# A change to a kernel

A Trainium2 kernel in raw Bass. Each change is traced through the code before it is run; then its result is given, and at the end why.

## The inputs

From the reference program:

~~~python
D_MODEL = 1024
BATCH = 1
SEQ = 1024
DEPTH = 1
DEC_BATCH = 8
DEC_SEQ = 8
PAST_LEN = 256
PAGE_SIZE = 128
D_MIX = D_MODEL
HEAD_DIM = 64
D_SB = D_MIX // 2
D_DIL = D_MIX - D_SB
N_HEADS_SB = D_SB // HEAD_DIM
N_HEADS_DIL = D_DIL // HEAD_DIM
DILATIONS = ((128, 1), (512, 4), (2048, 16))
MAX_WINDOW = 2048
Q_BLOCK = 128
NORM_EPS = 1e-6
SB_BIAS_INIT = -7.0
F32 = jnp.float32
kernel_name = 'hymba_stickbreak_dilated_alibi_step'
_drawn_inputs = setup_inputs
def setup_inputs(seed: int = 0) -> dict:
    key = jax.random.key(seed)
    ks = jax.random.split(key, 16)
    n_pages = PAST_LEN // PAGE_SIZE
    n_used = DEC_BATCH * n_pages
    n_pool = (5 * n_used + 3) // 4
    w_buf = min(MAX_WINDOW, PAST_LEN)
    nrm = lambda k, shp: jax.random.normal(k, shp, dtype=F32)
    page_table = jax.random.permutation(ks[0], n_pool)[:n_used].reshape(DEC_BATCH, n_pages).astype(jnp.int32)
    return {
        'x_prompt': nrm(ks[1], (BATCH, SEQ, D_MODEL)),
        'x_sample': nrm(ks[2], (DEC_BATCH, DEC_SEQ, D_MODEL)),
        'cache_k_sb': nrm(ks[3], (DEPTH, n_pool, PAGE_SIZE, N_HEADS_SB, HEAD_DIM)),
        'cache_v_sb': nrm(ks[4], (DEPTH, n_pool, PAGE_SIZE, N_HEADS_SB, HEAD_DIM)),
        'cache_k_dil': nrm(ks[5], (DEPTH, DEC_BATCH, w_buf, N_HEADS_DIL, HEAD_DIM)),
        'cache_v_dil': nrm(ks[6], (DEPTH, DEC_BATCH, w_buf, N_HEADS_DIL, HEAD_DIM)),
        'page_table': page_table,
        'pre_norm_w': 1.0 + 0.1 * nrm(ks[7], (DEPTH, D_MODEL)),
        'w_in': nrm(ks[8], (DEPTH, D_MODEL, 4 * D_SB + 4 * D_DIL)) * D_MODEL ** -0.5,
        'sb_bias': SB_BIAS_INIT + 0.1 * nrm(ks[13], (DEPTH, N_HEADS_SB)),
        'sb_norm_w': 1.0 + 0.1 * nrm(ks[9], (DEPTH, D_SB)),
        'dil_norm_w': 1.0 + 0.1 * nrm(ks[10], (DEPTH, D_DIL)),
        'w_out': nrm(ks[11], (DEPTH, D_MIX, D_MODEL)) * D_MIX ** -0.5,
        'post_norm_w': 1.0 + 0.1 * nrm(ks[12], (DEPTH, D_MODEL)),
    }
def setup_inputs(seed=0):
    import zlib
    import numpy as np
    out = dict(_drawn_inputs(seed))
    spreads = {}
    factors = {'sb_bias': 8.0}
    for name, (base, spread) in spreads.items():
        noise = np.random.default_rng([zlib.crc32(name.encode()), seed]).standard_normal(out[name].shape)
        drawn = base * np.exp(spread * noise) if base else spread * noise
        out[name] = __import__('jax').numpy.asarray(drawn.astype(out[name].dtype))
    for name, factor in factors.items():
        out[name] = (out[name] * factor).astype(out[name].dtype)
    return out
~~~

## The kernel

This version passes the check below. Parts that the changes do not touch are left out, as marked.

~~~python
import concourse.bass as bass
from concourse import mybir
from contextlib import ExitStack
F32 = mybir.dt.float32
F32R = mybir.dt.float32r
I32 = mybir.dt.int32
ACT = mybir.ActivationFunctionType
ALU = mybir.AluOpType
AX = mybir.AxisListType
P = 128
D = 1024
NK = D // P
HD = 64
NPAIR = 4
SEQ = 1024
NSAMP = 64
# ... lines 17 to 20 left out
SCALE = HD ** -0.5
FAR = 1e30
LINEAR = 40.0
# ... lines 24 to 26 left out
TILE_COL = {"Q": 0, "K": 512, "V": 1024, "G": 1536}
KINDS = list(TILE)
def _units(order):
    return [(g, k) for g in order for k in range(NK if g[0] in TILE else 1)]
UNITS = _units([("K", 0), ("K", 1), ("K", 2), ("Q", 0), ("Q", 1), ("Q", 2), ("V", 0), ("V", 1), ("TV", 0),
                ("V", 2), ("TV", 1), ("G", 0), ("TV", 2), ("G", 1), ("G", 2)])
for _group, _behind, _k in ((("M", 0), ("K", 0), 6), (("M", 1), ("K", 2), 4)):
    UNITS.insert(UNITS.index((_behind, _k)) + 1, (_group, 0))
UNITS_FIRST = [u for u in UNITS if u[0][0] != "M"]
FIRST_V = UNITS_FIRST.index((("V", 0), 0))
UNITS_LATE = [u for u in UNITS if u[0][0] != "G"]
UNITS_GATE = [u for u in UNITS if u[0][0] == "G"]
LAST_AT = {2: (("M", 0), 0), 6: (("M", 1), 0)}
def last_units(s):
    return UNITS_GATE[2 * s:2 * s + 2] + ([LAST_AT[s]] if s in LAST_AT else [])
def _order(units, small):
    out = []
    for u in units:
        if u and (u[0][0] not in TILE) == small and u[0] not in out:
            out.append(u[0])
    return out
BIG = _order(UNITS, False)
# ... lines 49 to 57 stand in the diff
STEP_END = {(h, g): STEPS.index((h, g, g)) + 1 for h in range(2) for g in range(4)}
FOLD_OF = [(0, 1), (1, 1), (0, 0), (1, 0)]
FOLD_END = [STEP_END[(h, 2 * c)] for h, c in FOLD_OF]
ROW_OFF = {}
_at = 0
for _h, _n in ((0, 6), (0, 7), (1, 6), (1, 7), (0, 3), (0, 2), (1, 3), (1, 2), (0, 1), (0, 0), (1, 1), (1, 0), (1, 5), (1, 4), (0, 5)):
    ROW_OFF[_h, _n] = _at
    _at += P * (_n + 1)
WORK_LEN = _at
ROW_OFF[0, 4] = ROW_OFF[0, 6]
FREE_AT = {(h, n): (-1, STEP_END[(h, n // 2)]) for h, n in ROWS}
FREE_AT[0, 4] = (0, STEP_END[(0, 3)])
FREE_AT[0, 6] = (-1, STEP_END[(0, 2)])
K_LOADS, V_LOADS = (16, 8), (17, 9)
STORED = (64 + 192 + 16, 64 + 16 + 32)
# ... lines 73 to 81 stand in the diff
    return [(off, r) for off in (0, 1) for r, at in enumerate(ROW_SLOT) if at + lag == s - NS * off]
# ... lines 83 to 88 stand in the diff
def unit_cost(u):
    if u is None:
        return 0.5
    (kind, j), _ = u
    if kind in TILE:
        return 3 * CHUNKS[j][2]
    return 2048 if kind == "M" else 800
# ... lines 96 to 102 stand in the diff
        if s >= 2 and (s % 2 == 0 or s == NS - 1):
            cost += 2 * step_columns(s // 2 - 1)
    return cost
def shares(units, first, haste=1.0):
    start = LEAD_FROM if first else 0
    own = [slot_cost(s, first) for s in range(start, NS)]
    costs = [unit_cost(u) for u in units]
    total, n, done, used, out = sum(own) + sum(costs), 0, 0.0, 0.0, []
    for x in range(len(own)):
        used += own[x]
        want = total * min(1.0, haste * (x + 1) / len(own)) - used
        begin = n
        while n < len(units) and (done + costs[n] / 2 <= want or x == len(own) - 1):
            done += costs[n]
            n += 1
        out.append(units[begin:n])
    return [[]] * start + out
SHARE = {"first": shares(UNITS_FIRST[FIRST_V:], True), "main": shares(UNITS, False), "late": shares(UNITS_LATE, False, 1.2), "last": [last_units(s) for s in range(NS)]}
def finished(units):
    return [u[0] for u in units if u and (u[0][0] not in TILE or u[1] == NK - 1)]
ENDED = {name: [finished(units) for units in share] for name, share in SHARE.items()}
# ... lines 124 to 132 left out
TURNS = {name: turn_order(name) for name in SHARE}
def big_no(ph, group):
    return NBIG * ph + BIG.index(group)
def small_no(ph, group):
    if isinstance(ph, int) and ph == 0:
        return SMALL_FIRST.index(group)
    if isinstance(ph, int) and ph >= 8:
        return NSMALL * 8 - 2 + 2 * (ph - 8) + group[1]
    return NSMALL * ph - 2 + SMALL.index(group)
def before(x, n):
    return isinstance(x, int) and x < n
def hymba_step(nc, x_prompt, x_sample, cache_k_sb, cache_v_sb, cache_k_dil, cache_v_dil, page_table,
               pre_norm_w, w_in, sb_bias, sb_norm_w, dil_norm_w, w_out, post_norm_w,
               c_square, c_prompt_table, c_sample_table, c_sample_mask,
               y_prompt, y_sample, k_sb_p, v_sb_p, k_sb_s, v_sb_s, k_dl_p, v_dl_p, k_dl_s, v_dl_s):
    stack = ExitStack()
    with stack:
        main = ExitStack()
        def sb(name, shape, dt=F32, ctx=stack):
            return ctx.enter_context(nc.sbuf_tensor(name, shape, dt))
        def sem(name):
            return stack.enter_context(nc.semaphore(name))
        gated = sb("gated", [P, 2, SEQ])
        samp = sb("samp", [P, 8, 3, NSAMP])
        consts = sb("consts", [P, 2, P])
        ident, head_mean = (consts[:, n, :] for n in range(2))
        bias_all = sb("bias_all", [P, 8])
        norm_w = sb("norm_w", [P, 8])
        eps_c = sb("eps_c", [P, 1])
        one_c = sb("one_c", [P, 1])
        pages = sb("pages", [1, 16], I32)
        small = sb("small", [P, 24])
        h_hi = sb("h_hi", [P, NK, TOK], F32R, main)
        h_lo = sb("h_lo", [P, NK, TOK], F32R, main)
        w_hi1 = sb("w_hi1", [P, NK, P], F32R, main)
        w_lo1 = sb("w_lo1", [P, NK, P], F32R, main)
        turn = sb("turn", [P, 2, 384], F32, main)
        w_raw = sb("w_raw", [P, 2, 4, P], F32, main)
        w_hi0 = sb("w_hi0", [P, NK, P], F32R, main)
        w_lo0 = sb("w_lo0", [P, NK, P], F32R, main)
        stage = sb("stage", [P, 2, 3, P], F32, main)
        q_hi0 = sb("q_hi0", [P, SEQ], F32R, main)
        q_lo0 = sb("q_lo0", [P, SEQ], F32R, main)
        k_hi0 = sb("k_hi0", [P, SEQ], F32R, main)
        k_lo0 = sb("k_lo0", [P, SEQ], F32R, main)
        v_st0 = sb("v_st0", [P, NBLK, 4, HD], F32R, main)
        q_hi1 = sb("q_hi1", [P, SEQ], F32R, main)
        q_lo1 = sb("q_lo1", [P, SEQ], F32R, main)
        k_hi1 = sb("k_hi1", [P, SEQ], F32R, main)
        k_lo1 = sb("k_lo1", [P, SEQ], F32R, main)
        v_st1 = sb("v_st1", [P, NBLK, 4, HD], F32R, main)
        w_hi, w_lo, v_st = (w_hi0, w_hi1), (w_lo0, w_lo1), (v_st0, v_st1)
        q_hi, q_lo, k_hi, k_lo = (q_hi0, q_hi1), (q_lo0, q_lo1), (k_hi0, k_hi1), (k_lo0, k_lo1)
        mask_t = sb("mask_t", [P, P], F32, main)
        work = sb("work", [P, WORK_LEN + 2048], F32, main)
        split = sb("split", [P, 2, 2, 512], F32R, main)
        head_t = sb("head_t", [P, SEQ], F32, main)
        mean_t = sb("mean_t", [P, 512], F32, main)
        tables = sb("tables", [P, 2, SEQ], F32, main)
# ... lines 192 to 227 left out
        ps = [stack.enter_context(nc.psum_tensor(n, s, F32)) for n, s in
              (("proj_bank", [P, 2, 512]), ("sc_bank", [P, 4, 512]), ("o_bank", [P, 2, 512]))]
        proj_bank, sc_bank, o_bank = ps
# ... lines 231 to 257 left out
        scored = sem("scored")
# ... lines 259 to 275 left out
        row_min = sem("row_min")
# ... lines 277 to 329 left out
        def row_tile(r):
            h, n = ROWS[r]
            return work[:, ROW_OFF[h, n]:ROW_OFF[h, n] + P * (n + 1)]
        def turn_bank(name, item, odd):
            return sc_bank[:, 2 + (TURNS[name].index(item) + odd) % 2, :]
# ... lines 335 to 352 left out
        def chunk_of(ph, j):
            c = 1 - j
            return slice(512 * c, 512 * c + 512)
        def mix(br, i):
            return bass.ds(i + 4 * br, 1) if not isinstance(i, int) else slice(i + 4 * br, i + 4 * br + 1)
        block = stack.enter_context(nc.Block())
        @block.sync
        def _(sp):
# ... lines 361 to 368 left out
            def store_rows(ph, br, i, kind, j):
                c0, n_p, _ = CHUNKS[j]
                nb = n_p // P
                if kind == "K":
                    sp.wait_ge(big_free, big_no(ph, ("K", j)) + 1)
                    hold(sp, "sp")
                    for x in range(4):
                        cols = bass.ds(i * P + 32 * x, 32)
                        own = stage[32 * x:32 * x + 32, j % 2].rearrange("p b c -> p (b c)")
                        dst = rows_p[br][0][c0:c0 + n_p, cols].rearrange("(b p) c -> p b c", p=32)
                        sp.dma_start(dst, own[:, 0:n_p].rearrange("p (b c) -> p b c", c=32)).then_inc(stage_out[j % 2], 16)
                        for a in range(2 if j == 2 else 0):
                            dst = rows_s[br][0][4 * a:4 * a + 4, :, cols]
# ... lines 382 to 386 left out
                cols = bass.ds(i * P, P)
                dst = rows_p[br][1][c0:c0 + n_p, cols].rearrange("(b p) c -> p b c", p=P)
                sp.dma_start(dst, stage[:, m % 2, 0:nb, :]).then_inc(stage_out[m % 2], 16)
                if j == 2:
                    dst = rows_s[br][1][:, :, cols]
# ... lines 392 to 398 left out
            def projection_traffic(ph, br, i, nxt):
                for kind, j in [u[0] for u in (UNITS_FIRST if isinstance(ph, int) and ph == 0 else UNITS)
                                if u[1] == (NK - 1 if u[0][0] in TILE else 0)]:
                    if kind in TILE and j == 0:
                        if TILE[kind] < 2:
                            load_tile(ph, br, i, KINDS[TILE[kind] + 2])
                            for c in range(2 if kind == "Q" and not before(ph, 2) else 0):
# ... lines 406 to 413 left out
            sp.dma_start(mask_t[:], c_square[:, 2, :]).then_inc(rows_in, 16)
# ... lines 415 to 438 left out
            def load_paged(i, kv):
                cols = slice(i * P, i * P + P)
                for n in range(16):
                    src = pool_rows[kv][bass.ds(page_of[n], 1), :, cols].rearrange("a p c -> (a p) c")
                    sp.dma_start((kc0, vc0)[kv][:, n, :], src).then_inc((k_in, v_in)[kv][0], 16)
            def load_windows(i, kv):
                cols = slice(i * P, i * P + P)
                for b in range(DB):
                    src = win_rows[kv][b, :, cols].rearrange("(g p) c -> p g c", p=P)
# ... lines 448 to 484 left out
            sp.wait_ge(copied, NPIECES * 7)
# ... lines 486 to 501 left out
            sp.wait_ge(copied, NPIECES * 8)
# ... lines 503 to 521 left out
            for half in range(2):
                cols = slice(512 * half, 512 * half + 512)
                sp.wait_ge(out_sum, 9 + half)
                sp.dma_start(ys[:, cols], m_out[0:NSAMP, 0, cols]).then_inc(y_out[0], 16)
# ... lines 526 to 529 left out
        def _(pe):
            mm = nc.tensor.matmul
            def project(ph, units, name, before_name=None, odd=0):
                for unit in units:
# ... lines 534 to 543 left out
                    bank = BIG.index((kind, j)) % 2
# ... lines 545 to 550 left out
                    o = proj_bank[:, bank, 0:n_all]
                    mm(o, w_hi[s][:, k, :], h_hi[:, k, c0:c0 + n_all], start=(k == 0), stop=False)
                    mm(o, w_hi[s][:, k, :], h_lo[:, k, c0:c0 + n_all], start=False, stop=False)
                    last = mm(o, w_lo[s][:, k, :], h_hi[:, k, c0:c0 + n_all], start=False, stop=(k == NK - 1))
                    if k == NK - 1:
                        last.then_inc(big_done, 1)
            def bank_free(ph, name, before_name, at):
                if at < 2:
                    if before_name is None:
                        return
                    ph, name, at = ph - 1, before_name, at + len(TURNS[before_name])
                what, j = TURNS[name][at - 2]
# ... lines 563 to 568 left out
            def small_group(ph, kind, j, name, before_name, odd=0):
                if name is None:
                    if j == 0:
                        pe.wait_ge(copied, NPIECES * 8)
                    else:
                        pe.wait_ge(low_set, NSTEPS * 8)
                    out = sc_bank[:, 3 * j, :]
                else:
                    bank_free(ph, name, before_name, TURNS[name].index((kind, j)))
                    out = turn_bank(name, (kind, j), odd)
                if kind == "M":
                    pe.wait_ge(squared, 2 * ph - 1 + j)
                    mm(out, head_mean, mean_t[:], start=True, stop=True).then_inc(small_done, 1)
# ... lines 582 to 585 left out
                for b in range(3):
                    rows = P if P * (b + 1) <= n_p else NSAMP
                    last = mm(out[0:rows, b * P:b * P + P], turn[:, m % 2, b * P:b * P + rows], ident,
                              start=True, stop=True, is_transpose=True)
                last.then_inc(small_done, 1)
            def turn_tokens(t, half):
                rows, n = (P if t < 8 else NSAMP), 2 * t + half
                pe.wait_ge(x_scaled, t + 1)
                if n >= 3:
                    pe.wait_ge(hl_set, n - 2)
                for b in range(4):
                    k = 4 * half + b
                    last = mm(sc_bank[:, n % 3, b * P:b * P + rows], x_in[t][0:rows, k * P:k * P + P],
                              ident[0:rows, 0:rows], start=True, stop=True, is_transpose=True)
                last.then_inc(x_turned, 1)
            pe.wait_ge(rows_in, 16 * 3)
            for t in range(9):
                j = t // 3
                if t % 3 == 0 and j > 0:
                    pe.wait_ge(hl_set, 6 * j)
                for half in range(2):
                    turn_tokens(t, half)
                    if j > 0:
                        n = 2 * (t % 3) + half
                        project(0, [(("K", j - 1), k) for k in range(n * NK // 6, (n + 1) * NK // 6)], "first")
            pe.wait_ge(hl_set, 18)
            project(0, [u for u in UNITS_FIRST[:FIRST_V] if u[0] not in (("K", 0), ("K", 1))], "first")
            def score(kind, i, p):
                a, br = phase_of(kind, i) - 1, 0 if kind == "sb" else 1
# ... lines 615 to 628 stand in the diff
                h, g, c = STEPS[k]
                if c == 0:
                    pe.wait_ge(probable, NROWS * (ph - 1) + max(ROWS.index((h, 2 * g)), ROWS.index((h, 2 * g + 1))) + 1)
                bank_free(ph, name, before_name, TURNS[name].index(("T", k)))
                bank = turn_bank(name, ("T", k), odd)
                for x in range(step_columns(k) // P):
                    kb, n = 2 * c + x // 2, 2 * g + x % 2
                    if c == g and x == 2:
                        n = 2 * g + 1
                    last = mm(bank[:, P * x:P * x + P], work[:, ROW_OFF[h, n] + P * kb:ROW_OFF[h, n] + P * kb + P], ident,
                              start=True, stop=True, is_transpose=True)
                last.then_inc(turned, 1)
            def values(ph, br, k):
                h, g, c = STEPS[k]
                a, half = ph - 1, g // 2
                f = FOLD_OF.index((h, half))
                if c == 0 and g % 2 == 1:
                    if k == 0:
                        pe.wait_ge(tv_set, 3 * a + 3)
                    if not (before(a, 1) and f < 2):
                        pe.wait_ge(folded, 4 * a + f)
                pe.wait_ge(low_set, NSTEPS * a + k + 1)
                for x in range(2):
                    st = v_st[br][:, 2 * c + x, 2 * h:2 * h + 2, :].rearrange("p a d -> p (a d)")
                    skip = P if c == g and x == 1 else 0
                    o = o_bank[:, f % 2, 256 * (g % 2) + skip:256 * (g % 2) + 256]
                    at = slice(256 * x, 256 * x + 256 - skip)
                    mm(o, st, a_hi[:, k % 2, at], start=(c == 0 and x == 0), stop=False, skip_group_check=True)
                    last = mm(o, st, a_lo[:, k % 2, at], start=False, stop=(c == g and x == 1), skip_group_check=True)
                last.then_inc(summed, 1)
            def turn_group(j, g, bank):
                for n in range(4 * g, 4 * g + 4):
                    last = mm(bank[:, (n % 4) * P:(n % 4) * P + P], kcs[j % 2][:, n, :], ident, start=True,
# ... lines 662 to 672 left out
            def sample_scores(j):
# ... lines 674 to 676 left out
                for r in range(2):
                    for x in range(4):
                        b, rows = 4 * r + x, slice(32 * x, 32 * x + 32)
                        mm(proj_bank[rows, r, 0:256], q_bd[:, b, :], kct[:, 2 * b:2 * b + 2, :], start=True, stop=True)
                    for x in range(4):
                        b, rows = 4 * r + x, slice(32 * x, 32 * x + 32)
                        last = mm(proj_bank[rows, r, 256:264], q_bd[:, b, :], samp[:, i + 4 * br, 1, b * DS:b * DS + DS],
                                  start=True, stop=True, skip_group_check=True)
                last.then_inc(s_pe, 1)
            def sample_turn(j):
# ... lines 687 to 690 left out
                for r in range(2):
                    for g in range(2):
                        mm(proj_bank[:, 0, (2 * r + g) * P:(2 * r + g) * P + P], zs[:, r, g * P:g * P + P], ident,
                           start=True, stop=True, is_transpose=True)
                for r in range(2):
                    last = mm(proj_bank[0:DS, 1, r * P:r * P + P], zs[:, r, 256:264], ident, start=True, stop=True, is_transpose=True)
                last.then_inc(s_pe, 1)
            def sample_values(j):
# ... lines 699 to 702 left out
                for r in range(2):
                    for g in range(3):
                        for x in range(4):
                            b, rows = 4 * r + x, slice(32 * x, 32 * x + 32)
                            w, v = (ut[:, 2 * r + g, rows], vcs[br][:, 2 * b + g, :]) if g < 2 else (un[:, r, rows], v_new[:, br, b, :])
                            last = mm(o_bank[rows, 0, r * P:r * P + P], w, v, start=(g == 0), stop=(g == 2), skip_group_check=True)
                last.then_inc(s_pe, 1)
            def sample_back(j):
                pe.wait_ge(s_dve, 6 * j + 5)
                for r in range(2):
                    last = mm(o_bank[:, 0, 256 + r * P:256 + r * P + P], ot[:, r, :], ident, start=True, stop=True, is_transpose=True)
                last.then_inc(s_pe, 1)
            def attention(kind, i, units, units_before, first=0, lead=True):
                ph, br = phase_of(kind, i), 0 if kind == "sb" else 1
                for s in range(first, NS):
# ... lines 718 to 723 left out
                    if first == 0 and s >= 2 and s % 2 == 0:
                        values(ph, br, s // 2 - 1)
# ... lines 726 to 729 left out
                if first == 0:
                    values(ph, br, NSTEPS - 1)
# ... lines 732 to 739 left out
            def output(b, first, end):
                for n in range(first, end):
                    half, e, p = n // 24, n % 24 // 3, n % 3
                    y, w = ((y_hi, wo_hi), (y_hi, wo_lo), (y_lo, wo_hi))[p]
                    last = mm(sc_bank[:, 2 * b + half, :], y[:, b, e, :], w[:, e, 512 * half:512 * half + 512],
# ... lines 745 to 777 left out
            def sample_means(first, end):
                pe.wait_ge(s_squared, 1 if first == 0 else 2)
                mm(o_bank[:, 1, NSAMP * first:NSAMP * end], head_mean, t_all[:, first:end, :].rearrange("p e n -> p (e n)"),
                   start=True, stop=True).then_inc(s_mean, 1)
            def last_output(half, first, end):
                for e in range(first, end):
                    for p, (y, w) in enumerate(((y_hi, wo_hi), (y_hi, wo_lo), (y_lo, wo_hi))):
                        last = mm(sc_bank[:, half, :], y[:, 0, e, :], w[:, e, 512 * half:512 * half + 512],
# ... lines 786 to 798 left out
        def _(act):
            av = nc.scalar.activation
            act.add_instruction(mybir.InstLoadActFuncSet(name=nc.get_next_instruction_name(), act_func_set_id=EXP_LN_SET,
                                                         engine=mybir.EngineType.Activation, ins=[], outs=[]))
            def evacuate(ph, br, i, groups):
                name, groups = groups
                for kind, j in groups:
# ... lines 806 to 808 left out
                    if kind == "M":
                        act.wait_ge(small_done, small_no(ph, (kind, j)) + 1)
                        src = sc_bank[:, 3 * j, :] if name is None else turn_bank(name, (kind, j), br)
                        av(mean_t[:], src, ACT.Ln, bias=eps_c[:, 0:1]).then_inc(rooted, 1)
                        act.wait_ge(rooted, 4 * (ph - 1) + 2 * j + 1)
                        av(mean_t[:], mean_t[:], ACT.Exp, scale=-0.5).then_inc(rooted, 1)
                        continue
                    if kind in TILE:
                        act.wait_ge(big_done, big_no(ph, (kind, j)) + 1)
                        src = proj_bank[:, BIG.index((kind, j)) % 2, :]
                    if kind == "K":
                        av(k_hi[br][:, c0:c0 + n_p], src[:, 0:n_p], ACT.Copy).then_inc(hi_set, 1)
                    elif kind == "Q":
                        av(q_hi[br][:, c0:c0 + n_p], src[:, 0:n_p], ACT.Copy,
                           scale=(SCALE if br == 0 else -SCALE)).then_inc(hi_set, 1)
                    elif kind == "G":
                        n = 3 * ph + j
                        act.wait_ge(gate_min, n + 1)
                        av(turn[:, j % 2, 0:n_p], turn[:, j % 2, 0:n_p], ACT.Exp).then_inc(gate_act, 1)
                        act.wait_ge(gate_act, 3 * n + 1)
                        av(turn[:, j % 2, 0:n_p], turn[:, j % 2, 0:n_p], ACT.Ln, bias=one_c[:, 0:1]).then_inc(gate_act, 1)
                    else:
# ... lines 831 to 836 left out
                        ins = av(stage[:, m % 2, 0:nb, :].rearrange("p b c -> p (b c)"), src[:, 0:n_p], ACT.Copy)
                        if j == 2:
                            ins = av(stage[0:NSAMP, m % 2, 2, :], src[0:NSAMP, 2 * P:3 * P], ACT.Copy)
                        ins.then_inc(stage_v, 1)
# ... lines 841 to 843 left out
            def follow(ph, br, i, groups):
                for kind, j in groups[1]:
                    if kind == "G":
                        n, n_p = 3 * ph + j, CHUNKS[j][1]
                        act.wait_ge(gate_act, 3 * n + 2)
                        av(turn[:, j % 2, 0:n_p], turn[:, j % 2, 0:n_p], ACT.Exp, scale=-1.0).then_inc(gate_act, 1)
            def fold(ph, which):
                h, c = FOLD_OF[which]
                own, other = slice(HD * h, HD * h + HD), slice(HD * (1 - h), HD * (1 - h) + HD)
# ... lines 853 to 855 left out
            def load_table(h, head):
                act.dma_start(tables[:, h], c_prompt_table[bass.ds(head, 1)].rearrange("a p n -> (a p) n")).then_inc(table_in[h], 16)
# ... lines 858 to 860 left out
            def token_stats(t):
                rows, c = (P if t < 8 else NSAMP), 12 + 4 * (t % 2)
# ... lines 863 to 867 left out
                av(junk[0:rows, :], x_in[t][0:rows], ACT.Square, accum_out=small[0:rows, c:c + 1]).then_inc(x_sum, 1)
                act.wait_ge(x_sum, 3 * t + 1)
                av(small[0:rows, c + 1:c + 2], small[0:rows, c:c + 1], ACT.Ln, scale=1.0 / D,
                   bias=eps_c[0:rows, 0:1]).then_inc(x_sum, 1)
                act.wait_ge(x_sum, 3 * t + 2)
                av(small[0:rows, c + 2:c + 3], small[0:rows, c + 1:c + 2], ACT.Exp, scale=-0.5).then_inc(x_sum, 1)
# ... lines 874 to 876 left out
            for t in range(9):
                rows = P if t < 8 else NSAMP
                if t + 2 < 9:
                    token_stats(t + 2)
                for half in range(2):
                    n = 2 * t + half
                    act.wait_ge(x_turned, n + 1)
                    av(h_hi[:, 4 * half:4 * half + 4, t * P:t * P + rows],
                       sc_bank[:, n % 3, :].rearrange("p (b n) -> p b n", b=4)[:, :, 0:rows], ACT.Copy).then_inc(hh_set, 1)
                if t in (5, 8):
                    evacuate(0, 0, 0, ("first", [("K", t // 3 - 1)]))
            for group in FIRST[2:]:
                evacuate(0, 0, 0, ("first", [group]))
            def high_part(a, k, name, odd):
                n = step_columns(k)
                act.wait_ge(turned, NSTEPS * a + k + 1)
                if not (before(a, 1) and k < 2):
                    act.wait_ge(summed, NSTEPS * a + k - 1)
                av(a_hi[:, k % 2, 0:n], turn_bank(name, ("T", k), odd)[:, 0:n], ACT.Copy).then_inc(high_set, 1)
            def soften(kind, i, r):
                row, n = row_tile(r), P * (ROWS[r][1] + 1)
                h, m = ROWS[r]
                act.wait_ge(copied, NPIECES * (phase_of(kind, i) - 1) + 2 * PIECES.index((m, m // 4)) + h + 1)
                if kind == "dl":
                    av(row, row, ACT.Exp, scale=-1.0, bias=small[:, 4 + r % 4:5 + r % 4],
                       accum_out=small[:, 8 + r % 4:9 + r % 4]).then_inc(dl_exp, 1)
                    return
                tmp = sums[:, r % 2, 0:n]
                if not (before(i, 1) and r < 2):
                    act.wait_ge(sb_diff, NROWS * i + r - 1)
                av(tmp, row, ACT.Exp).then_inc(sb_exp, 1)
                act.wait_ge(sb_exp, NROWS * i + r + 1)
                av(tmp, tmp, ACT.Ln, bias=one_c[:, 0:1]).then_inc(sb_ln, 1)
            def probability(i, r):
                act.wait_ge(sb_diff, NROWS * i + r + 1)
                av(row_tile(r), row_tile(r), ACT.Exp).then_inc(probable, 1)
            def copy_keys(n, bank):
                g = n % 4
                act.wait_ge(kct_turned, n + 1)
                av(kct[:, 4 * g:4 * g + 4, :].rearrange("p n c -> p (n c)"), bank, ACT.Copy).then_inc(kct_set, 1)
            def sample_soften(j):
                act.wait_ge(s_dve, 6 * j + 1)
                if j % 2 == 0:
                    av(es[:], zs[:], ACT.Exp).then_inc(s_act, 1)
                    act.wait_ge(s_act, 4 * j + 1)
                    av(es[:], es[:], ACT.Ln, bias=one_c[:, 0:1]).then_inc(s_act, 1)
                    return
                for r in range(2):
                    av(es[:, r], zs[:, r], ACT.Exp, scale=-1.0, bias=small[:, r:r + 1],
                       accum_out=small[:, 2 + r:3 + r]).then_inc(s_act, 1)
            def sample_weights(j):
                if j % 2 == 0:
                    act.wait_ge(s_dve, 6 * j + 3)
                    av(zs[:], zs[:], ACT.Exp).then_inc(s_act, 1)
# ... lines 931 to 939 left out
            def sample_root(first, end):
# ... lines 941 to 943 left out
                av(t, o_bank[:, 1, NSAMP * first:NSAMP * end], ACT.Ln, bias=eps_c[:, 0:1]).then_inc(s_root, 1)
                act.wait_ge(s_root, done + 1)
                av(t, t, ACT.Exp, scale=-0.5).then_inc(s_root, 1)
# ... lines 947 to 954 left out
            def attention(kind, i, units, units_before, first=0, last=False):
                ph = phase_of(kind, i)
                now, then = projections(kind, i, units, units_before)
                for s in range(first, NS):
# ... lines 959 to 969 left out
                    if units_before is not None and not (kind == "sb" and before(i, 1)) and s == 0:
# ... lines 971 to 1002 left out
            def output_norm(n):
# ... lines 1004 to 1008 left out
                bank = sc_bank[:, 2 * b:2 * b + 2, :].rearrange("p a n -> p (a n)")
                av(m_out[:, b], bank, ACT.Square, accum_out=small[:, c:c + 1]).then_inc(out_root, 1)
                act.wait_ge(out_root, 3 * n + 1)
                av(small[:, c + 1:c + 2], small[:, c:c + 1], ACT.Ln, scale=1.0 / D, bias=eps_c[:, 0:1]).then_inc(out_root, 1)
                act.wait_ge(out_root, 3 * n + 2)
                av(small[:, c + 2:c + 3], small[:, c + 1:c + 2], ACT.Exp, scale=-0.5).then_inc(out_root, 1)
# ... lines 1015 to 1017 left out
            def sample_tile(n):
# ... lines 1019 to 1029 left out
                if j == 2:
                    act.wait_ge(s_gate, 1)
                    av(g_all[:], g_all[:], ACT.Exp).then_inc(s_gate, 1)
                    act.wait_ge(s_gate, 2)
                    av(g_all[:], g_all[:], ACT.Ln, bias=one_c[:, 0:1]).then_inc(s_gate, 1)
                if j == 4:
                    act.wait_ge(s_gate, 4)
                    av(g_all[:], g_all[:], ACT.Exp, scale=-1.0).then_inc(s_gate, 1)
# ... lines 1038 to 1046 left out
            for half in range(2):
# ... lines 1048 to 1050 left out
                av(m_out[:, 0, 512 * half:512 * half + 512], sc_bank[:, half, :], ACT.Square,
                   accum_out=small[:, 12 + half:13 + half]).then_inc(half_sum, 1)
            act.wait_ge(half_sum, 2)
            act.wait_ge(half_eps, 1)
            av(small[:, 15:16], small[:, 13:14], ACT.Ln, scale=1.0 / D, bias=small[:, 14:15]).then_inc(half_root, 1)
            act.wait_ge(half_root, 1)
            av(small[:, 15:16], small[:, 15:16], ACT.Exp, scale=-0.5).then_inc(half_root, 1)
        @block.vector
        def _(dve):
# ... lines 1060 to 1062 left out
            def evacuate(ph, br, i, groups):
# ... lines 1064 to 1068 left out
                for kind, j in groups:
# ... lines 1070 to 1072 left out
                    if kind in TILE:
                        src, free = proj_bank[:, BIG.index((kind, j)) % 2, :], big_free
# ... lines 1075 to 1081 left out
                    if kind == "K":
# ... lines 1083 to 1088 left out
                        ins = ve.transpose(stage[:, j % 2].rearrange("p b c -> p (b c)")[:, 0:n_all], src[:, 0:n_all])
                    elif kind == "Q":
                        c = SCALE if br == 0 else -SCALE
                        ins = ve.scalar_tensor_tensor(q_lo[br][:, c0:c0 + n_p], src[:, 0:n_p], c,
                                                      q_hi[br][:, c0:c0 + n_p].bitcast(F32), ALU.mult, ALU.subtract)
                        if j == 2:
                            ins = ve.tensor_scalar(kept(0), tail, c, None, ALU.mult)
                    elif kind == "V":
                        ins = ve.tensor_copy(turn[:, (3 + j) % 2, 0:n_all], src[:, 0:n_all])
                    elif kind == "G":
                        t = gated[:, br, c0:c0 + n_p]
                        if j == 0 and not before(ph, 2):
# ... lines 1101 to 1103 left out
                        ve.tensor_scalar(turn[:, j % 2, 0:n_p], src[:, 0:n_p], -1.0, LINEAR, ALU.mult, ALU.min).then_inc(gate_min, 1)
                        ins = ve.tensor_copy(t, src[:, 0:n_p])
                        if j == 2:
                            ins = ve.tensor_copy(kept(2), tail)
                    else:
                        nb, b0 = n_p // P, c0 // P
                        ins = ve.tensor_tensor(v_st[br][:, b0:b0 + nb, 1:3, :],
                                               src[:, 0:n_p].rearrange("p (b h d) -> p b h d", b=nb, h=2),
                                               v_st[br][:, b0:b0 + nb, 0:4:3, :].bitcast(F32), ALU.subtract)
                    ins.then_inc(free, 1)
# ... lines 1114 to 1134 left out
            def fold(ph, which):
                h, c = FOLD_OF[which]
                rows = head_t[HD * h:HD * h + HD, c * 512:c * 512 + 512]
                dve.wait_ge(fold_hi, 4 * (ph - 1) + which + 1)
                ve.tensor_tensor(rows, o_bank[HD * h:HD * h + HD, which % 2, :], rows, ALU.add).then_inc(folded, 1)
# ... lines 1140 to 1142 left out
            def scale_tokens(t):
                rows, c = (P if t < 8 else NSAMP), 12 + 4 * (t % 2)
                dve.wait_ge(x_sum, 3 * t + 3)
                ve.scalar_tensor_tensor(x_in[t][0:rows], x_in[t][0:rows], small[0:rows, c + 2:c + 3], pre_row[0:rows, :],
                                        ALU.mult, ALU.mult).then_inc(x_scaled, 1)
            scale_tokens(0)
            for t in range(9):
                rows = P if t < 8 else NSAMP
                if t + 1 < 9:
                    scale_tokens(t + 1)
                for half in range(2):
                    n = 2 * t + half
                    dve.wait_ge(hh_set, n + 1)
                    dst = (slice(None), slice(4 * half, 4 * half + 4), slice(t * P, t * P + rows))
                    ve.tensor_tensor(h_lo[dst], sc_bank[:, n % 3, :].rearrange("p (b n) -> p b n", b=4)[:, :, 0:rows],
# ... lines 1158 to 1161 left out
                evacuate(0, 0, 0, ("first", [group]))
            dve.wait_ge(consts_in, 16 * 3)
            ve.memset(head_t[:], 0.0)
            ve.memset(gated[:, 1, :], 0.0).then_inc(folded, 1)
            gate_of = [None]
            def low_part(a, k, name, odd):
                n = step_columns(k)
                dve.wait_ge(high_set, NSTEPS * a + k + 1)
                ve.tensor_tensor(a_lo[:, k % 2, 0:n], turn_bank(name, ("T", k), odd)[:, 0:n], a_hi[:, k % 2, 0:n].bitcast(F32),
                                 ALU.subtract).then_inc(low_set, 1)
            def copy_scores(kind, i, p):
                n, c = PIECES[p]
                a, cols, final = phase_of(kind, i) - 1, piece_columns(p), c == n // 4
                if kind == "sb" and p == 0:
                    ve.tensor_copy(small[:, 20:22], bias_all[:, bass.ds(i * 2, 2)]).then_inc(bias_set, 1)
                    dve.wait_ge(bias_set, i + 1)
                if kind == "dl" and p == 0:
                    for h in range(2):
                        dve.wait_ge(table_in[h], 16 * i + 16)
                for h in range(2):
                    r = ROWS.index((h, n))
                    when, step = FREE_AT[h, n]
                    if c == 0 and not (before(a, 1) and when < 0):
# ... lines 1185 to 1202 stand in the diff
                    for h in range(2):
                        r = ROWS.index((h, n))
                        dve.wait_ge(row_min, 8 * i + r + 1)
                        ve.tensor_tensor(small[:, 4 + r % 4:5 + r % 4], small[:, 4 + r % 4:5 + r % 4], small[:, r % 4:r % 4 + 1], ALU.min)\
                            .then_inc(copied, 1)
            def running_sum(kind, i, r):
                if kind == "sb":
                    dve.wait_ge(sb_ln, NROWS * i + r + 1)
                    back = sums[:, r % 2, 0:P * (ROWS[r][1] + 1)][:, ::-1]
                    ve.tensor_tensor_scan(back, back, back, 0.0, ALU.add, ALU.max).then_inc(sb_sum, 1)
                    return
                row = row_tile(r)
                dve.wait_ge(dl_exp, NROWS * i + r + 1)
                ve.reciprocal(small[:, 8 + r % 4:9 + r % 4], small[:, 8 + r % 4:9 + r % 4]).then_inc(dl_rec, 1)
                dve.wait_ge(dl_rec, NROWS * i + r + 1)
                ve.tensor_scalar(row, row, small[:, 8 + r % 4:9 + r % 4], None, ALU.mult).then_inc(probable, 1)
            def prepare(j):
                q = samp[:, j // 2 + 4 * (j % 2), 0, :].rearrange("p (b n) -> p b n", b=DB)
                ve.tensor_copy(q_bd[0:HD, :, 0:DS], q[0:HD])
                ve.tensor_copy(q_bd[HD:P, :, DS:2 * DS], q[HD:P]).then_inc(qbd_set, 1)
            def sample_terms(j):
                i, br = j // 2, j % 2
                if br == 0:
                    dve.wait_ge(s_pe, 4 * j + 1)
                    b = s_bias[:, 1, i:i + 1]
                    new = s_mask[:, 0:DS].rearrange("p (a n) -> p a n", a=1).to_broadcast((P, 2, DS))
                    ve.tensor_scalar(zs[:, :, 0:256], proj_bank[:, :, 0:256], b, LINEAR, ALU.add, ALU.min)
                    ve.scalar_tensor_tensor(zs[:, :, 256:264], proj_bank[:, :, 256:264], b, new, ALU.add, ALU.min).then_inc(s_dve, 1)
# ... lines 1231 to 1233 left out
                for r in range(2):
                    ins = ve.tensor_tensor_reduce(out=zs[:, r], in0=proj_bank[:, r, 0:264], in1=s_table[:], scale=1.0,
                                                  scalar=3.0 * FAR, op0=ALU.add, op1=ALU.min, accum_out=small[:, r:r + 1])
                ins.then_inc(s_dve, 1)
            def sample_shares(j):
                dve.wait_ge(s_act, 4 * j + 2)
                if j % 2 == 0:
                    for r in range(2):
                        back = es[:, r][:, ::-1]
                        ins = ve.tensor_tensor_scan(back, back, back, 0.0, ALU.add, ALU.max)
                    ins.then_inc(s_dve, 1)
# ... lines 1245 to 1247 left out
                ve.reciprocal(small[:, 2:4], small[:, 2:4]).then_inc(s_dve, 1)
                dve.wait_ge(s_dve, 6 * j + 2)
                for r in range(2):
                    ins = ve.tensor_scalar(zs[:, r], es[:, r], small[:, 2 + r:3 + r], None, ALU.mult)
                ins.then_inc(s_dve, 1)
# ... lines 1253 to 1264 left out
            def attention(kind, i, units, units_before, first=0, last=False):
# ... lines 1266 to 1269 left out
                for s in range(first, NS):
# ... lines 1271 to 1281 left out
                    if units_before is not None and not (kind == "sb" and before(i, 1)) and s == 1:
# ... lines 1283 to 1286 left out
                    if last and s == 25:
# ... lines 1288 to 1292 left out
                        ve.scalar_tensor_tensor(s_bias[:, 1], bias_all[:, 1:8:2], s_mask[:, DS + 1:DS + 2], s_bias[:, 0],
                                                ALU.mult, ALU.add).then_inc(consts_set, 1)
                        dve.wait_ge(consts_set, 3)
                        prepare(0)
                    if last and s == 36:
                        gate_chunk(2 * NPAIR + 1, 0, 1, slice(7, 8))
# ... lines 1299 to 1308 left out
            def output_scale(n):
# ... lines 1310 to 1312 left out
                bank = sc_bank[:, 2 * b:2 * b + 2, :].rearrange("p a n -> p (a n)")
                ve.scalar_tensor_tensor(m_out[:, b], bank, small[:, c + 2:c + 3], post_row[:], ALU.mult, ALU.mult)\
                    .then_inc(out_norm, 1)
            def sample_tile(n):
# ... lines 1317 to 1329 left out
                if n == 0:
                    gate_chunk(2 * NPAIR + 1, 1, 1, slice(7, 8))
# ... lines 1332 to 1334 left out
            def sample_gate(j):
                if j == 1:
                    ve.tensor_scalar(g_all[:], gate_in, -1.0, LINEAR, ALU.mult, ALU.min).then_inc(s_gate, 1)
# ... lines 1338 to 1370 left out
            ve.tensor_scalar(small[:, 14:15], small[:, 12:13], 1.0 / D, EPS, ALU.mult, ALU.add).then_inc(half_eps, 1)
            for half in range(2):
                cols = slice(512 * half, 512 * half + 512)
                dve.wait_ge(half_sum, half + 1)
                ve.tensor_tensor(m_out[:, 0, cols], sc_bank[:, half, :], post_row[:, cols], ALU.mult).then_inc(half_scaled, 1)
            dve.wait_ge(half_root, 2)
            dve.wait_ge(x2_in[0], 80)
            for half in range(2):
                cols = slice(512 * half, 512 * half + 512)
                dve.wait_ge(half_scaled, half + 1)
                ve.scalar_tensor_tensor(m_out[0:NSAMP, 0, cols], m_out[0:NSAMP, 0, cols], small[0:NSAMP, 15:16], x_out[0:NSAMP, 0, cols],
                                        ALU.mult, ALU.add).then_inc(out_sum, 1)
        @block.gpsimd
        def _(pool):
            gp = nc.gpsimd
            def split(ph, kind, h):
# ... lines 1387 to 1390 left out
                elif not before(ph, 1):
                    pool.wait_ge(big_done, big_no(ph - 1, (KINDS[t + 2], 2)) + 1)
                hold(pool, "pool")
                ks = slice(4 * h, 4 * h + 4)
# ... lines 1395 to 1404 left out
            def square_chunk(ph, j):
                if j == 0:
                    pool.wait_ge(folded, 1 if before(ph, 2) else 4 * (ph - 1) - 1)
# ... lines 1408 to 1412 left out
            def difference(i, r):
                pool.wait_ge(sb_sum, NROWS * i + r + 1)
                gp.tensor_tensor(row_tile(r), row_tile(r), sums[:, r % 2, 0:P * (ROWS[r][1] + 1)], ALU.subtract)\
# ... lines 1416 to 1448 left out
            for e in range(8):
                pool.wait_ge(wo_hi_set, e + 1)
                for cols in (slice(0, 512), slice(512, D)):
                    ins = gp.tensor_tensor(wo_lo[:, e, cols], wo_raw[:, e, cols], wo_hi[:, e, cols].bitcast(F32), ALU.subtract)
                ins.then_inc(wo_set, 1)
            square_chunk(2 * NPAIR + 1, 0)
            def low(n):
# ... lines 1456 to 1463 left out
            def residual(n):
# ... lines 1465 to 1467 left out
                gp.tensor_tensor(m_out[:, b], m_out[:, b], x_out[:, b], ALU.add).then_inc(out_sum, 1)
            low(0)
            square_chunk(2 * NPAIR + 1, 1)
            low(1)
            for n in range(8):
                if n + 2 < 8:
                    low(n + 2)
                residual(n)
def _constants():
# ... lines 1477 to 1481 left out
    sq[:, 2] = np.where(k[:, None] > k[None, :], LINEAR, -1e30)
# ... lines 1483 to 1495 left out
    mask[:, :, :, 0:8] = np.where(q[:, None] > q[None, :], LINEAR, -1e30)
# ... lines 1497 to 1521 left out
~~~

## The check

Each version is built for the chip and then run in the instruction-level simulator with its race detector on. The run must end, and the outputs must be finite and agree with the reference within bounds. A version can fail by a data race, a semaphore race, a deadlock, NaN or inf, wrong values, a read of memory that it has not written, or a refusal by the build. The simulator fills memory that was never written with NaN and refuses most reads of bytes that still belong to an earlier tile.

## Change 1, to the kernel above

~~~diff
--- before.py
+++ after.py
@@ -49,9 +49,10 @@
 SMALL = _order(UNITS, True)
 SMALL_FIRST = _order(UNITS_FIRST, True)
 NBIG, NSMALL = len(BIG), len(SMALL)
-PAIRS = (6, 7, 5, 4, 3, 2, 1, 0)
+PAIRS = (6, 7, 5, 1, 4, 2, 3, 0)
 ROWS = [(h, n) for n in PAIRS for h in range(2)]
 PIECES = [(n, c) for n in PAIRS for c in range(n // 4 + 1)]
+BESIDE = {(1, 0): (5, 1), (2, 0): (4, 1)}
 NPIECES = 2 * len(PIECES)
 STEPS = [(h, g, c) for g in (3, 2, 1, 0) for h in range(2) for c in range(g + 1)]
 NROWS, NSTEPS = len(ROWS), len(STEPS)
@@ -73,9 +74,9 @@
 TOKENS = [4, 5, 6, 7, 0, 1, 2, 3]
 NS = 2 * NSTEPS
 HIGH_AT = {14 + 2 * e: e for e in range(8)}
-PIECE_SLOT = [-15, -12, -9, -6, 2, 5, 8, 11, 14, 17, 20, 22]
+PIECE_SLOT = [-15, -12, -9, -6, 2, 5, 5, 8, 11, 11, 17, 20]
 LEAD_FROM = NS + PIECE_SLOT[0]
-ROW_SLOT = [PIECE_SLOT[PIECES.index((n, n // 4))] + 2 * h for h, n in ROWS]
+ROW_SLOT = [PIECE_SLOT[PIECES.index((n, n // 4))] + 2 * h + (3 if (n, 0) in BESIDE else 0) for h, n in ROWS]
 def pieces_at(s):
     return [(off, p) for off in (0, 1) for p, at in enumerate(PIECE_SLOT) if at == s - NS * off]
 def rows_at(s, lag):
@@ -83,6 +84,9 @@
 def piece_columns(p):
     n, c = PIECES[p]
     return min(512, P * (n + 1) - 512 * c)
+def piece_at(p):
+    at = piece_columns(PIECES.index(BESIDE[PIECES[p]])) if PIECES[p] in BESIDE else 0
+    return slice(at, at + piece_columns(p))
 def step_columns(k):
     _, g, c = STEPS[k]
     return 512 if c < g else 384
@@ -96,7 +100,7 @@
 def slot_cost(s, first):
     cost = 0
     for _, p in pieces_at(s):
-        cost += 3 * piece_columns(p) + 300
+        cost += 3 * piece_columns(p) + (0 if PIECES[p] in BESIDE else 300)
     if not first:
         if s % 2 == 0:
             cost += 260 * (step_columns(s // 2) // P)
@@ -615,14 +619,15 @@
                 n, c = PIECES[p]
                 if p == 0:
                     pe.wait_ge(big_free, NBIG * a + 6)
-                if not (before(a, 1) and p == 0):
+                if not (before(a, 1) and p == 0) and PIECES[p] not in BESIDE:
                     pe.wait_ge(copied, NPIECES * a + 2 * p)
                 cols = piece_columns(p)
                 qq, kk = slice(P * n, P * n + P), slice(512 * c, 512 * c + cols)
                 for h in range(2):
                     for x, (q, k) in enumerate(((q_hi, k_hi), (q_hi, k_lo), (q_lo, k_hi))):
                         rows = slice(HD * h, HD * h + HD)
-                        last = mm(sc_bank[:, h, 0:cols], q[br][rows, qq], k[br][rows, kk], start=(x == 0), stop=(x == 2))
+                        last = mm(sc_bank[:, h, piece_at(p)], q[br][rows, qq], k[br][rows, kk], start=(x == 0), stop=(x == 2),
+                                  skip_group_check=True)
                         if x == 2:
                             last.then_inc(scored, 1)
             def turn_rows(ph, k, name, before_name, odd):
@@ -1185,18 +1190,19 @@
                         dve.wait_ge(turned, NSTEPS * (a + when) + step)
                     dve.wait_ge(scored, NPIECES * a + 2 * p + h + 1)
                     row = row_tile(r)[:, 512 * c:512 * c + cols]
+                    bank = sc_bank[:, h, piece_at(p)]
                     if kind == "sb":
                         b, past = small[:, 20 + h:21 + h], cols - P if final else cols
                         if past:
-                            ins = ve.tensor_scalar(row[:, 0:past], sc_bank[:, h, 0:past], b, LINEAR, ALU.add, ALU.min)
+                            ins = ve.tensor_scalar(row[:, 0:past], bank[:, 0:past], b, LINEAR, ALU.add, ALU.min)
                         if final:
-                            ins = ve.scalar_tensor_tensor(row[:, past:cols], sc_bank[:, h, past:cols], b, mask_t[:], ALU.add, ALU.min)
+                            ins = ve.scalar_tensor_tensor(row[:, past:cols], bank[:, past:cols], b, mask_t[:], ALU.add, ALU.min)
                         ins.then_inc(copied, 1)
                         continue
                     hold(dve, "dve")
                     low = small[:, 4 + r % 4:5 + r % 4] if c == 0 else small[:, r % 4:r % 4 + 1]
                     at = 1024 - P * (n + 1) + 512 * c
-                    ins = ve.tensor_tensor_reduce(out=row, in0=sc_bank[:, h, 0:cols], in1=tables[:, h, at:at + cols],
+                    ins = ve.tensor_tensor_reduce(out=row, in0=bank, in1=tables[:, h, at:at + cols],
                                                   scale=1.0, scalar=3.0 * FAR, op0=ALU.add, op1=ALU.min, accum_out=low)
                     ins.then_inc(row_min if c == 1 else copied, 1)
                 if kind == "dl" and c == 1:
~~~

### Trace

1. The diff, hunk by hunk.
   - `PAIRS` becomes (6,7,5,1,4,2,3,0), which reorders `ROWS` and `PIECES`. `BESIDE` maps (1,0) to (5,1) and (2,0) to (4,1).
   - `PIECE_SLOT` gets doubled slots 5 and 11. `ROW_SLOT` adds 3 for rows whose piece is in `BESIDE`.
   - `piece_at` gives the column slice in `sc_bank[:, h]`.
   - `slot_cost` drops 300 for a beside piece, which affects only the spreading of projection units.
   - PE `score`: beside pieces skip the wait on `copied`, write `sc_bank[:, h, piece_at(p)]`, and set `skip_group_check=True`.
   - DVE `copy_scores`: reads `bank` instead of `sc_bank[:, h, 0:cols]`. The semaphores `copied` and `row_min` and the `small` columns stay textually as they were.

2. New indices.
   - `PIECES`: 0 (6,0), 1 (6,1), 2 (7,0), 3 (7,1), 4 (5,0), 5 (5,1), 6 (1,0), 7 (4,0), 8 (4,1), 9 (2,0), 10 (3,0), 11 (0,0).
   - There are still 12 pieces, so `NPIECES` = 24.
   - `ROWS` index r: n=6 gives 0,1; n=7 gives 2,3; n=5 gives 4,5; n=1 gives 6,7; n=4 gives 8,9; n=2 gives 10,11; n=3 gives 12,13; n=0 gives 14,15. Before the change n=4 had r = 6,7.

3. Do the slices fit a bank? (5,1) has 768-512 = 256 columns and (1,0) has 256, giving 256:512. (4,1) has 128 and (2,0) has 384, giving 128:512. Both end at column 512, the bank's limit in fp32, and (5,1) and (4,1) themselves keep `at` = 0. The width of `bank` equals `cols`, so every DVE operand shape agrees.

4. Does `start=True` of piece 6 damage piece 5? The Trainium skill, on PSUM, says the flag clears written-bits over the bank and not data. Piece 5's group of three matmuls is closed before piece 6 issues, and matmuls complete in order. The sums stay.

5. Bank sharing in time. PE issues piece 5 for h=0 and h=1, and then piece 6 for h=0 has no `copied` wait. DVE starts reading bank 0 at `scored >= 24a + 11`, the increment of piece 5 at h=0. Nothing printed orders that read against PE's write of columns 256:512 in the same bank and quadrants. The Trainium skill's page on PSUM calls a TensorE write beside a VectorE read of one bank and quadrant a collision even at disjoint columns. So this is a genuine hazard on the chip. The byte ranges are disjoint, however, so whether this check reports it depends on its granularity.

6. The wait after a beside piece. Piece 7 waits `copied >= 24a + 14`, which covers pieces 0 to 6, both heads. Piece 10 waits 24a + 20, covering pieces 0 to 9. The bytes of each shared bank are therefore drained before reuse.

7. Row buffers. (0,4) reuses the bytes of (0,6) and waits `turned` for `STEP_END[(0,3)]` = 4 at its c=0 piece, slot 8, the same slot as before. (h,1) moves up to slot 5 and waits for the previous phase's `STEP_END[(h,0)]`. All of that phase's steps have been issued by then. No slot cycle appears here.

8. Row order. `ROW_SLOT` runs -12,-10,-6,-4,5,7,8,10,11,13,14,16,17,19,20,22, which is rising. In-order counts such as `sb_ln` and `probable` follow r. `turn_rows` takes the larger index of its two rows, so g=2 waits for r=8 or 9. That matches the new order.

9. Counts tied to r in `copy_scores`, the dl branch. Each piece ends in `ins.then_inc(row_min if c == 1 else copied, 1)`. After a c=1 piece, DVE runs `dve.wait_ge(row_min, 8 * i + r + 1)` for each h before it does the minimum and increments `copied`. Who raises `row_min`? Only c=1 pieces do: (6,1), (7,1), (5,1), (4,1), two heads each, 8 per dl phase. That fits the base `8 * i`.

10. Running it by hand for i=0.
    - (6,1): two increments bring it to 2; waits are r+1 = 1 and 2. Both are met.
    - (7,1): value 4; waits 3 and 4. Both are met.
    - (5,1): value 6; waits 5 and 6. Both are met.
    - (1,0), r=6,7: c=0, so these increment `copied`, not `row_min`.
    - (4,1): value 8; r=8 and 9, so the waits are 9 and 10. The first is not met.

    Before the change n=4 had r = 6,7, giving waits 7 and 8 against the value 8. The formula needs all c=1 rows to occupy r = 0..7, and moving n=1 ahead of n=4 breaks that.

11. Could anything later raise `row_min` past 8? The next increments are DVE's own c=1 pieces of the following dl phase, behind this wait in its stream. They cannot run. DVE stays at the wait. `copied` then lacks the two increments of piece 8, so ACT's `soften` for r=8 and PE's `score` of piece 10 (`copied >= 24a + 20`) also stop. A middle phase i=1 would ask for 17 against 16, and the last, i=3, for 33 against 32, so the fault does not depend on timing.

12. The `small` columns in dl. `copy_scores` writes `small[:, 4 + r % 4]`. For r=9 that is column 5 at slot 8 (piece (4,0)), while `soften` for r=5, with row slot 7, reads column 5 as its bias. The former spacing was at least three slots and is now one. The ordering rests on DVE's `running_sum` wait on `dl_exp` preceding that write, and the lags are left out. This is an unproven second possibility of a race.

13. Weighing. The wait for 9 on a counter that stops at 8 is certain on every schedule and needs no hidden line. The bank sharing of step 5 arises earlier, in the stick-breaking phase, but is reported only if the detector works by bank. The `small` reuse depends on unseen lags. The forecast is a hang in the first dilated phase at piece (4,1), with a data race as the less likely first report.

Verdict before the run: it deadlocks (chance of passing: 3 in 100).

### Result

The version failed with a data race.

~~~text
PsumBankConflict: PSUM bank conflict (core 0): DVE READ(sc_bank) and the earlier PE WRITE(sc_bank) both use PSUM bank 2, partitions 0-31, and nothing orders them: the earlier instruction is PE instruction #459 and engine DVE is only synchronized with PE instructions through #453.
Prior Instruction I-2009 :  PE Matmult out=[dt.float32@sc_bank_set+256:[[2048, 128], [1, 256]]] in=[dt.float32r@k_hi0_set:[[1024, 64], [1, 256]], dt.float32r@q_lo0_set+128:[[1024, 64], [1, 128]]] start_tensor_calc=False stop_tensor_calc=True tile_size=(64, 128) tile_position=(0, 0)  update:S[scored]++1
Current Instruction I-8774 : DVE TensorScalarPtr wait:S[scored]>=11 out=[dt.float32@work_set+8320:[[10624, 128], [1, 128]]] in=[dt.float32@sc_bank_set:[[2048, 128], [1, 128]], dt.float32@small_set+20:[[24, 128], [1, 1]], 40] op0=AluOpType.add reverse0=False op1=AluOpType.min reverse1=False apply_transpose=False is_tensor_scalar_addr=False is_scalar_tensor_tensor=False is_tensor_tensor_scan=False negate_second_output=False 
~~~

## Trying a fix

Step 5 found it: PE #459, the last matmul of piece (1,0) at h=0, writes `sc_bank` columns 256:512, in PSUM bank 2, while DVE I-8774, waiting only for `scored` >= 11, reads piece (5,1). Steps 10 and 12 name two further faults, mended here too.

~~~diff
--- before.py
+++ after.py
@@ -88,4 +88,6 @@
     at = piece_columns(PIECES.index(BESIDE[PIECES[p]])) if PIECES[p] in BESIDE else 0
     return slice(at, at + piece_columns(p))
+def last_in_bank(p):
+    return max([p] + [PIECES.index(guest) for guest, host in BESIDE.items() if host == PIECES[p]])
 def step_columns(k):
     _, g, c = STEPS[k]
@@ -904,6 +906,6 @@
                 act.wait_ge(copied, NPIECES * (phase_of(kind, i) - 1) + 2 * PIECES.index((m, m // 4)) + h + 1)
                 if kind == "dl":
-                    av(row, row, ACT.Exp, scale=-1.0, bias=small[:, 4 + r % 4:5 + r % 4],
-                       accum_out=small[:, 8 + r % 4:9 + r % 4]).then_inc(dl_exp, 1)
+                    av(row, row, ACT.Exp, scale=-1.0, bias=small[:, 2 + r % 5:3 + r % 5],
+                       accum_out=small[:, 7 + r % 5:8 + r % 5]).then_inc(dl_exp, 1)
                     return
                 tmp = sums[:, r % 2, 0:n]
@@ -1189,5 +1191,5 @@
                     if c == 0 and not (before(a, 1) and when < 0):
                         dve.wait_ge(turned, NSTEPS * (a + when) + step)
-                    dve.wait_ge(scored, NPIECES * a + 2 * p + h + 1)
+                    dve.wait_ge(scored, NPIECES * a + 2 * last_in_bank(p) + h + 1)
                     row = row_tile(r)[:, 512 * c:512 * c + cols]
                     bank = sc_bank[:, h, piece_at(p)]
@@ -1201,5 +1203,5 @@
                         continue
                     hold(dve, "dve")
-                    low = small[:, 4 + r % 4:5 + r % 4] if c == 0 else small[:, r % 4:r % 4 + 1]
+                    low = small[:, 2 + r % 5:3 + r % 5] if c == 0 else small[:, h:h + 1]
                     at = 1024 - P * (n + 1) + 512 * c
                     ins = ve.tensor_tensor_reduce(out=row, in0=bank, in1=tables[:, h, at:at + cols],
@@ -1209,6 +1211,6 @@
                     for h in range(2):
                         r = ROWS.index((h, n))
-                        dve.wait_ge(row_min, 8 * i + r + 1)
-                        ve.tensor_tensor(small[:, 4 + r % 4:5 + r % 4], small[:, 4 + r % 4:5 + r % 4], small[:, r % 4:r % 4 + 1], ALU.min)\
+                        dve.wait_ge(row_min, 8 * i + sum(m > 3 for _, m in ROWS[:r + 1]))
+                        ve.tensor_tensor(small[:, 2 + r % 5:3 + r % 5], small[:, 2 + r % 5:3 + r % 5], small[:, h:h + 1], ALU.min)\
                             .then_inc(copied, 1)
             def running_sum(kind, i, r):
@@ -1220,7 +1222,7 @@
                 row = row_tile(r)
                 dve.wait_ge(dl_exp, NROWS * i + r + 1)
-                ve.reciprocal(small[:, 8 + r % 4:9 + r % 4], small[:, 8 + r % 4:9 + r % 4]).then_inc(dl_rec, 1)
+                ve.reciprocal(small[:, 7 + r % 5:8 + r % 5], small[:, 7 + r % 5:8 + r % 5]).then_inc(dl_rec, 1)
                 dve.wait_ge(dl_rec, NROWS * i + r + 1)
-                ve.tensor_scalar(row, row, small[:, 8 + r % 4:9 + r % 4], None, ALU.mult).then_inc(probable, 1)
+                ve.tensor_scalar(row, row, small[:, 7 + r % 5:8 + r % 5], None, ALU.mult).then_inc(probable, 1)
             def prepare(j):
                 q = samp[:, j // 2 + 4 * (j % 2), 0, :].rearrange("p (b n) -> p b n", b=DB)
~~~

DVE now reads a shared bank after its guest's last matmul: 13 and 14 for piece (5,1). The `row_min` waits for n=4 become 7 and 8. Five columns for bias and sum keep columns 2 to 11 and restore a least reuse gap of three slots, as before the change. The risks are a left-out line between the paired scores that waits on DVE, and the moved projection units; both look small. Chance of passing: 77 in 100.

The patched version passed the check.

The run confirms the patched version as a whole, in the simulator; it was not run on a chip. The raised `scored` wait cures the bank conflict and gives up DVE's read of a host piece beside PE's write of its guest. The `row_min` and column hunks were not tested alone. "Steps 10 and 12 name two further faults" overstates step 12, which left its race as "an unproven second possibility".

## Why change 1 failed

The check's rule is that two engines' accesses to one PSUM bank and partitions need an order, whatever the columns. Before the change every piece after the first of all had it from `pe.wait_ge(copied, NPIECES * a + 2 * p)`, which the change skips for `BESIDE` pieces. A chip would be exposed too: the Trainium skill's PSUM page reports the collision error and wrong reads, disjoint columns included.

The trace in hindsight. Step 5 found the pair, the bank and the value 11, then discounted them: "whether this check reports it depends on its granularity". The skill page works by bank × quadrant, so disjoint columns were no reason to rank the pair low. Step 13 then ranked a later hang above it, although the pair is first met in the stick-breaking phase and the hang in a dilated one.

Steps 9 to 11 recount correctly: (4,1) with r=8 needs 9 while `row_min` stops at 8. The failing version stopped before that hang was reached. In the patched version `sum(m > 3 for _, m in ROWS[:r + 1])` gives 7 and 8.

Step 12 is correct for r=5 and r=9, but omits the same one-slot gap for r=7 (row slot 10) and r=11 (piece (2,0), slot 11). No run shows whether either raced. In the patched version these columns are `2 + r % 5`, so reuse comes five rows later.

To carry over. When a change packs a second matmul result into a PSUM bank that another engine evacuates, check that each read and each write by different engines on the same partition quadrant are ordered, whatever their columns: either the reader waits for the write, as in the patch, or the write waits for the read, as `copied` did before the change. Rank an unordered pair by when it is first met.
